# A change to a kernel

A Trainium2 kernel in raw Bass. Each change is traced through the code before it is run; then its result is given, and at the end why.

## The inputs

From the reference program:

~~~python
D_MODEL = 1024
BATCH = 1
SEQ = 1024
DEPTH = 1
CHUNK = 64
N_LEFT_CHUNKS = 8
BAND_CHUNKS = N_LEFT_CHUNKS + 1
BAND = BAND_CHUNKS * CHUNK
LEFT_PAD = N_LEFT_CHUNKS * CHUNK
MIX_WIDTH = D_MODEL
CONV_WIDTH = MIX_WIDTH // 2
ATTN_WIDTH = MIX_WIDTH - CONV_WIDTH
HEAD_DIM = 64
N_HEADS = ATTN_WIDTH // HEAD_DIM
CONV_GROUPS = 8
CONV_K = 3
REL_CLIP = 128
D_FF = -(-8 * D_MODEL // (3 * 256)) * 256
PROJ_WIDTH = 3 * CONV_WIDTH + 3 * ATTN_WIDTH
EPS = 1e-6
NEG_INF = -1e30
kernel_name = "hybrid_shortconv_chunkattn_sandwich_trunk"
_drawn_inputs = setup_inputs
def setup_inputs(seed: int = 0) -> dict:
    key = jax.random.key(seed)
    ks = jax.random.split(key, 14)
    f32 = jnp.float32
    def gain(k, n):
        return 1.0 + 0.1 * jax.random.normal(k, (DEPTH, n), f32)
    return {
        "x": jax.random.normal(ks[0], (BATCH, SEQ, D_MODEL), f32),
        "w_in": jax.random.normal(ks[1], (DEPTH, D_MODEL, PROJ_WIDTH), f32) * D_MODEL ** -0.5,
        "w_conv": jax.random.normal(ks[2], (DEPTH, CONV_WIDTH, CONV_K), f32) * CONV_K ** -0.5,
        "rel_bias": 0.5 * jax.random.normal(ks[3], (DEPTH, N_HEADS, 2 * REL_CLIP + 1), f32),
        "g_conv_out": gain(ks[4], CONV_WIDTH),
        "g_attn_out": gain(ks[5], ATTN_WIDTH),
        "w_out": jax.random.normal(ks[6], (DEPTH, MIX_WIDTH, D_MODEL), f32) * MIX_WIDTH ** -0.5,
        "g_pre_mix": gain(ks[7], D_MODEL),
        "g_post_mix": gain(ks[8], D_MODEL),
        "g_pre_ffn": gain(ks[9], D_MODEL),
        "g_post_ffn": gain(ks[10], D_MODEL),
        "w_ffn_in": jax.random.normal(ks[11], (DEPTH, D_MODEL, 2 * D_FF), f32) * D_MODEL ** -0.5,
        "w_ffn_out": jax.random.normal(ks[12], (DEPTH, D_FF, D_MODEL), f32) * D_FF ** -0.5,
    }
def setup_inputs(seed=0):
    import zlib
    import numpy as np
    out = dict(_drawn_inputs(seed))
    spreads = {}
    factors = {}
    for name, (base, spread) in spreads.items():
        noise = np.random.default_rng([zlib.crc32(name.encode()), seed]).standard_normal(out[name].shape)
        drawn = base * np.exp(spread * noise) if base else spread * noise
        out[name] = __import__('jax').numpy.asarray(drawn.astype(out[name].dtype))
    for name, factor in factors.items():
        out[name] = (out[name] * factor).astype(out[name].dtype)
    return out
~~~

## The kernel

This version passes the check below. Parts that the changes do not touch are left out, as marked.

~~~python
from contextlib import ExitStack, contextmanager
import concourse.bass as bass
from concourse import mybir
F32 = mybir.dt.float32
F32R = mybir.dt.float32r
I32 = mybir.dt.int32
ALU = mybir.AluOpType
ACT = mybir.ActivationFunctionType
P = 128
EPS = 1e-6
NEG = -1e30
class Chain:
    def __init__(self, engine, sem):
        self.engine, self.sem, self.count, self.base = engine, sem, 0, 0
# ... lines 15 to 20 left out
        before = self.count
# ... lines 22 to 26 left out
def trunk_layer(nc, x, w_in, w_conv, rel_bias, g_conv_out, g_attn_out, w_out, g_pre_mix, g_post_mix,
                g_pre_ffn, g_post_ffn, w_ffn_in, w_ffn_out, out):
    _, SEQ, D = x.shape
    _, CONV, TAPS = w_conv.shape
    _, HEADS, REL = rel_bias.shape
    ATTN = g_attn_out.shape[1]
    FF = w_ffn_out.shape[1]
    HD = ATTN // HEADS
    CLIP = (REL - 1) // 2
    CHUNK = 64
    LEFT = 8 * CHUNK
    NT = SEQ // P
    KT = D // P
    PAIRS = HEADS // 2
    UNITS = 2 * NT
    BAND = LEFT + P
    STEPS = NT + 1
    HALF = SEQ // 2
    NF = FF // P
    assert CONV // P == PAIRS and NT == 8 and KT == 8 and HD == 64 and D == SEQ == 1024 and NF == 22
    FIRST = 2
    OUT0 = FIRST + 5 * (PAIRS - 1) + 3
    PASSES = [(0, 1, 2), (3, 4, 5), (6, 7)]
    ROWS = [0, 1, 2, 4, 5, 6, 7, 3] + [3, 7, 6, 5, 0, 1, 2, 4] + [4, 2, 1, 0, 3, 7, 6, 5]
# ... lines 51 to 54 left out
    OPS = 7
    PLAIN = 2
    ROUNDS = NF - PLAIN
# ... lines 58 to 62 left out
    RING = 6
    SLOTS = 12
# ... lines 65 to 77 left out
    with ctx:
        def sb(name, shape, dt=F32):
            return ctx.enter_context(nc.sbuf_tensor(name, shape, dt))
        def sem(name):
            return ctx.enter_context(nc.semaphore(name))
        hT = sb("hT", [P, 2, KT, SEQ], F32R)
# ... lines 84 to 91 left out
        ident = sb("ident", [P, P])
# ... lines 93 to 96 left out
        lsum = sb("lsum", [P, UNITS])
        osq = sb("osq", [P, UNITS])
        omax = sb("omax", [P, 1])
        o_raw = sb("o_raw", [P, NT, P])
        o_eps = sb("o_eps", [P, UNITS])
# ... lines 102 to 113 left out
        psum = ctx.enter_context(nc.psum_tensor("psum", [P, 4 * 1024], F32))
        PP = [psum[:, n * 1024:(n + 1) * 1024] for n in range(4)]
        def row(n, width=SEQ, at=0):
            return arena[:, n * SEQ + at:n * SEQ + at + width]
        yT = 0
        BIAS = 8
        QN, KN = 13, 14
        V_ROWS = (18, 3, 15, 7)
        CV, CU, CR = 19, 20, 21
# ... lines 123 to 125 left out
        s_sb = [misc[:, n * BAND:(n + 1) * BAND] for n in range(2)] + [row(n, BAND) for n in (16, 17)]
        pT = [misc[:, (2 + n) * BAND:(3 + n) * BAND] for n in range(2)]
        turned = misc[:, :].rearrange("p (h b) -> p h b", b=BAND)
        ext = row(CR, ERW)[0:HEADS, :]
        relb = row(CU, REL)[0:HEADS, :]
        o_turned = row(16, P, BAND)
        JUNK = CV
        GPRE = 15
        def row_r(n):
            return arena_r[:, n * SEQ:(n + 1) * SEQ]
        first_w = [(row_r(13), row_r(14)), (row_r(16), row_r(17))]
        v_raw = [raw[:, 0, :], raw[:, 1, :], misc[:, 0:SEQ], misc[:, SEQ:2 * SEQ]]
        def v_weights(part, k):
            return ws[:, k // 2, part, k % 2 * 512:(k % 2 + 1) * 512]
# ... lines 140 to 146 stand in the diff
        junk_out = misc[:, 2 * SEQ:2 * SEQ + 512].bitcast(mybir.dt.bfloat16)
        T34, T12 = 0, 8
        even_h, odd_h = [[hT[:, part, :, :].rearrange("p k (m e s) -> p k m e s", e=2, s=P)[:, :, :, e, :]
                          for part in range(2)] for e in range(2)]
        t34 = [arena_r[:, T34 * SEQ:(T34 + KT) * SEQ].rearrange("p (k m a s) -> p k m a s", k=KT, a=2, s=P)[:, :, :, part, :]
               for part in range(2)]
        t12 = arena_r[:, T12 * SEQ:(T12 + 8) * SEQ].rearrange("p (b a k c) -> p b a k c", b=2, a=2, k=KT)
# ... lines 154 to 170 left out
        def out_op(c, part):
            slot = c % SLOTS
# ... lines 173 to 181 left out
        BANK = [psum[:, n * 512:(n + 1) * 512] for n in range(4)]
# ... lines 183 to 222 left out
        def out_slot(c):
            return ((0, 2, 1, 3), (3, 1, 2, 0), (0, 2, 1, 3))[c // KT][c % 4]
# ... lines 225 to 251 left out
        proj_free = sem("proj_free")
# ... lines 253 to 258 left out
        half_free = [sem(f"half_free{n}") for n in range(2)]
# ... lines 260 to 263 left out
        exp_done = sem("exp_done")
        pT_psum = sem("pT_psum")
        pT_act = sem("pT_act")
        pT_dve = sem("pT_dve")
        o_psum = sem("o_psum")
        o_copied = sem("o_copied")
        o_back = sem("o_back")
        o_sq = sem("o_sq")
        o_ready = sem("o_ready")
        tile_free = sem("tile_free")
# ... lines 274 to 277 left out
        conv_var = sem("conv_var")
# ... lines 279 to 283 left out
        conv_norm = sem("conv_norm")
        conv_mixed = sem("conv_mixed")
        oT_psum = sem("oT_psum")
        oT_read = sem("oT_read")
# ... lines 288 to 342 left out
        out_stored = [sem(f"out_stored{n}") for n in range(4)]
        last_stored = sem("last_stored")
        dve_seq = sem("dve_seq")
        block = ctx.enter_context(nc.Block())
        def keys(u):
# ... lines 348 to 354 stand in the diff
            return t * UNITS + u
        def tile(t, i):
            return t * NT + i
        def chunk(t, j):
# ... lines 359 to 370 stand in the diff
                sp.dma_start(raw[:, slot, :].rearrange("p (k n) -> p k n", k=KT) if len(src.shape) == 3
                             else raw[:, slot, :], src).then_inc(raw_landed[slot], 16)
            def free(g):
                sp.wait_ge(w_split, g - 1)
            def col(w, at):
# ... lines 376 to 400 left out
            for g in range(OUT0, FIN0):
# ... lines 402 to 404 left out
                if g == OUT0 + 4:
                    sp.wait_ge(o_psum, PAIRS * NT)
# ... lines 407 to 424 left out
            for c in range(CHUNKS):
                p, i = c // NP, c % NP
                to = raw_ring[c % RING]
# ... lines 428 to 598 left out
        def _(pe):
            mm = nc.tensor.matmul
            tr = nc.tensor.transpose
            def transpose_h(n, src):
                pe.wait_ge(h_ready, n + 1)
                for k in range(KT):
# ... lines 605 to 616 stand in the diff
                return last
            def scores(t, s):
                (first, n), start = keys(2 * s), scores_at(2 * s)
                for at, end in ((start, min(start + max(n, 256), 512)), (512, start + n)):
                    if at >= end:
                        continue
                    for n_pass, (qp, kp) in enumerate(((0, 0), (0, 1), (1, 0))):
                        for h in range(2):
                            heads = slice(h * HD, (h + 1) * HD)
                            last = mm(PP[h][:, at:end], q_parts[qp][heads, s * P:(s + 1) * P],
# ... lines 627 to 659 stand in the diff
                def fill(place):
                    for _ in range(fills[s][place]):
# ... lines 662 to 734 stand in the diff
                for i in range(NT):
                    last = mm(bank[:, 2 * i:2 * i + 2], row(CU, P, i * P), group[:, :], start=True, stop=True)
                return last
            def conv_norms(bank, first, n):
                for b in range(n):
                    last = tr(bank[:, b * P:(b + 1) * P], row(CR, P, (first + b) * P), ident[:, :])
                return last
            def values(i, steps, part):
                for j in steps:
# ... lines 744 to 748 left out
                    wp, hp = ((0, 0), (1, 0), (0, 1))[part]
                    for k in (2 * j, 2 * j + 1):
                        last = mm(v_bank(i), hT[:, hp, k, i * P:(i + 1) * P], v_weights(wp, k),
# ... lines 752 to 776 left out
            for i in range(2, NT):
# ... lines 778 to 781 left out
                for part in (HIGH, LOW_W, LOW_H):
                    last = values(i, range(4), part)
# ... lines 784 to 796 left out
            def down(c, first, last_k):
                tiles, slot = PASSES[c // KT], out_slot(c)
                for n, tile in enumerate(tiles):
                    pair = PP[out_pair(tile)]
# ... lines 801 to 803 left out
                    for a, wp in ((hi, 0), (hi, 1), (lo, 0)):
                        for half in range(2):
                            last = mm(pair[:, half * 512:(half + 1) * 512], a, ws[:, slot, wp, half * 512:(half + 1) * 512],
                                      start=(first is not None and a is hi and wp == 0), stop=(last_k and a is lo))
                    if last_k and n < len(tiles) - 1:
                        last.then_inc(y_psum, 1)
                last.then_inc(chunk_used, 1)
            before = {10: 0, 12: 1, 13: 2, 19: 3, 21: 4, 23: 5}
            for c in range(len(PASSES) * KT):
# ... lines 813 to 824 left out
                    if i == 5:
                        pe.wait_ge(t_first, 4)
                        pe.wait_ge(e_copied, 3)
                    transpose_h(NT + i, YS[i % 3])
# ... lines 829 to 835 stand in the diff
                    conv_stats(PP[3]).then_inc(conv_stat, 1)
                if c == 6:
                    pe.wait_ge(conv_rs, PAIRS)
                    conv_norms(PP[3], 0, NT).then_inc(conv_norm, 1)
# ... lines 840 to 845 stand in the diff
                        pe.wait_ge(mix_done, 1)
                    if p == 1 and n >= 1:
                        pe.wait_ge(y_copied, n)
                    if p == 2 and n == 0:
# ... lines 850 to 854 left out
            def first_tiles(c, at, end):
                if at == 0:
                    pe.wait_ge(w_split, FIN0 + c + 1)
                for k in range(KT):
                    project(ffn_slot(c), k, c, ((at, end),), end == SEQ)
# ... lines 860 to 878 left out
            def multiply(n, i, free=()):
# ... lines 880 to 883 left out
                bank = BANK[(0, 1, 2, 0, 3, 2, 3)[i]]
                fresh_bank = i not in (3, 6)
                for k in range(4):
                    for w, part in ((hi, 0), (hi, 1), (lo, 0)):
                        last = mm(blocks(bank), w[:, k * P:(k + 1) * P], b_operand(i, part, k),
# ... lines 889 to 903 left out
            def out_tile(c, n, at=0, end=512, spare=False):
                p, i = c // NP, c % NP
                bank = out_bank(5, 0) if spare else out_bank(p, n)
                (ah, al), (bh, bl) = out_op(c, 0), out_op(c, 1)
                for a, b in ((ah, bh), (ah, bl), (al, bh)):
                    fresh_bank = c == CHUNKS - BY_TILE if spare else i == 0 and p < OPS - 1
                    last = mm(bank[:, at:end], a[:, n * P:(n + 1) * P], b[:, at:end],
# ... lines 911 to 929 left out
            for n, at, end in ((0, 0, 512), (1, 0, 512), (2, 0, 512), (3, 0, 256), (3, 256, 512)):
                if at > 0:
                    pe.wait_ge(q11_made, 1)
                for c in range(CHUNKS - BY_TILE, CHUNKS):
                    if n == 0:
                        pe.wait_ge(out_split, 2 * c + 2)
                    last = out_tile(c, n, at, end, at > 0)
                last.then_inc(f_psum, 1)
        @block.scalar
        def _(act):
            go = nc.scalar.activation
# ... lines 941 to 955 left out
            def high_hT(n):
                act.wait_ge(hT_psum, n + 1)
                for src, dst in h_parts(0, n):
                    last = go(dst, src, ACT.Copy)
                last.then_inc(hT_hi, 1)
# ... lines 961 to 963 left out
            def high_v(j):
                act.wait_ge(v_landed[j], 16)
                go(ws[:, j, 0, :], v_raw[j], ACT.Copy).then_inc(v_hi, 1)
            def copy_v(i):
# ... lines 968 to 970 left out
                go(v_tile(i), v_bank(i), ACT.Copy).then_inc(v_copied, 1)
            def high_first_w(g):
                act.wait_ge(raw_landed[g], 16)
                go(first_w[g][0], raw[:, g, :], ACT.Copy).then_inc(w_hi, 1)
# ... lines 975 to 985 left out
            high(FIRST, 0, 0, None)
            high(FIRST + 1, 1, 1, None)
            act.wait_ge(bias_landed, 32)
            for h in range(4):
                go(bias[:, (4 + h) * BAND:(5 + h) * BAND], turned[:, h, ::-1], ACT.Copy).then_inc(bias_turned, 1)
            scale = HD ** -0.5
            act.wait_ge(chunk_used, 1)
            go(q_parts[0], PP[1], ACT.Copy, scale=scale).then_inc(qk_high, 1)
            act.wait_ge(chunk_used, 2)
            go(k_parts[0], PP[2], ACT.Copy).then_inc(qk_high, 1)
            def exp(t, u):
                act.wait_ge(biased, unit(t, u) + 1)
# ... lines 998 to 1009 stand in the diff
                    act.wait_ge(o_sq, unit(t, u))
                go(sq_junk[:, :], o_raw[:, u // 2, (u % 2) * HD:(u % 2 + 1) * HD], ACT.Square,
                   scale=HD ** -0.5, accum_out=osq[:, u:u + 1]).then_inc(o_sq, 1)
            def read_half(g, dst, half):
                at = half * HALF
                if half:
# ... lines 1016 to 1022 stand in the diff
                read_half(chunk(t, HC), CV, half)
            def high_in(g):
                high(g, g % 2, g % 2, g - 1)
            def high_q(t):
                act.wait_ge(scores_psum, t * NT + NT)
                for half in range(2):
                    act.wait_ge(half_free[half], chunk(t, Q) - FIRST + 1)
                go(q_parts[0], row(QN), ACT.Copy, scale=scale).then_inc(qk_high, 1)
            def high_k(t):
                for half in range(2):
# ... lines 1033 to 1094 stand in the diff
                   crs[:, :].rearrange("p (g o) -> p g o", o=1).broadcast_to([P, 16, HD]), ACT.Copy
                   ).then_inc(conv_rs, 1)
            def square_conv(t):
                for half in range(2):
                    act.wait_ge(half_free[half], chunk(t, BG) - FIRST + 1)
                go(row(CU), row(CV), ACT.Square).then_inc(conv_sq, 1)
            def split_out_w(c):
                g = OUT0 + LOAD[c]
                act.wait_ge(raw_landed[g % 2], (g // 2) * 16 + 16)
                act.wait_ge(chunk_used, OUT0 - 1 if c < 2 else OUT0 if c == 2 else OUT0 + 2 if c == 3 else OUT0 + c - 3)
                go(ws[:, out_slot(c), 0, :], raw[:, g % 2, :], ACT.Copy).then_inc(w_hi, 1)
            def split_out_a(c):
                if c < 2:
                    hi, src = first_a(c)[0], row(yT + ROWS[c], 3 * P)
                else:
                    hi, src = hT[:, 0, ROWS[c], :], row(yT + ROWS[c])
                    act.wait_ge(chunk_used, OUT0)
                if c == 6:
                    act.wait_ge(oT_read, PAIRS)
                if c == 7:
                    act.wait_ge(mix_done, 1)
                go(hi, src, ACT.Copy).then_inc(a_hi, 1)
            def split_rest(r):
                go(hT[:, 0, r, 3 * P:], row(yT + r, 5 * P, 3 * P), ACT.Copy).then_inc(a_hi, 1)
# ... lines 1119 to 1123 left out
            def copy_y(i):
# ... lines 1125 to 1130 left out
                pair = i % 4 if i < 6 else i - 4
                go(row(YS[i % 3]), PP[pair], ACT.Copy).then_inc(y_copied, 1)
# ... lines 1133 to 1139 left out
            def copy_even(m):
# ... lines 1141 to 1144 left out
                for half in range(1 if banks_for_h(n)[1] == 512 else 2):
                    width = SEQ if banks_for_h(n)[1] == 512 else 512
                    at = banks_for_h(n)[0] + half * banks_for_h(n)[1]
                    last = go(EVEN[m][:, half * 512:half * 512 + width], psum[:, at:at + width], ACT.Copy)
# ... lines 1149 to 1278 left out
        def _(dve):
            chain = Chain(dve, dve_seq)
            ts, tt, stt = nc.vector.tensor_scalar, nc.vector.tensor_tensor, nc.vector.scalar_tensor_tensor
# ... lines 1282 to 1288 left out
            def low(n_hi, slot, raw_slot):
                dve.wait_ge(w_hi, n_hi)
                tt(ws[:, slot, 1, :], raw[:, raw_slot, :], ws[:, slot, 0, :].bitcast(F32),
                   ALU.subtract).then_inc(w_split, 1)
# ... lines 1293 to 1299 left out
            def low_hT(n):
# ... lines 1301 to 1307 left out
                for (src, dst), (_, hi) in zip(h_parts(1, n), h_parts(0, n)):
                    last = tt(dst, src, hi.bitcast(F32), ALU.subtract)
                last.then_inc(hT_done, 1)
            dve.wait_ge(gpre_landed, 16)
            def norm_x(n):
                dve.wait_ge(x_rs, n + 1)
                stt(row(n), row(n), xrs[:, n:n + 1], row(GPRE), ALU.mult, ALU.mult).then_inc(h_ready, 1)
# ... lines 1315 to 1326 left out
            nc.vector.memset(gate[:, :], 0.0).then_inc(tile_free, 1)
            dve.wait_ge(qk_high, 2)
            scale = HD ** -0.5
            stt(q_parts[1], PP[1], scale, q_parts[0].bitcast(F32), ALU.mult, ALU.subtract).then_inc(proj_free, 1)
            tt(k_parts[1], PP[2], k_parts[0].bitcast(F32), ALU.subtract).then_inc(proj_free, 1)
            dve.wait_ge(proj_free, 2)
            nc.vector.memset(nmax[:, :], 0.0).then_inc(qk_ready, 2)
            dve.wait_ge(bias_ready, 2)
            def add_bias(t, u):
                (_, n), at = keys(u), scores_at(u)
                dve.wait_ge(scores_psum, t * NT + u // 2 + 1)
                if unit(t, u) >= 1:
                    dve.wait_ge(biased, unit(t, u))
                nc.vector.memset(gate[:, :], 0.0)
                head = 2 * t + u % 2
                chain(nc.vector.tensor_tensor_reduce(
                    out=s_sb[u % 4][:, 0:n], in0=PP[u % 2][:, at:at + n],
# ... lines 1344 to 1358 stand in the diff
            def conv_mix(t, part):
                half = 512 * part
                dve.wait_ge(conv_norm, 2 * t + part + 1)
                stt(row(t, 512, half), PP[2][:, 0:512], cur[:, 3:4], row(CV, 512, half), ALU.mult, ALU.mult
                    ).then_inc(conv_mixed, 1)
            def tap(n):
                if n == 0:
                    chain(ts(row(CV), cu[:, 0:SEQ], cur[:, 0:1], None, ALU.mult))
                else:
                    chain(stt(row(CV), cu[:, n:n + SEQ], cur[:, n:n + 1], row(CV), ALU.mult, ALU.add))
            def read_half(t, j, half):
                g, at = chunk(t, j), half * HALF
                if half:
                    dve.wait_ge(chunk_used, g + 1)
                else:
                    dve.wait_ge(half_used, g - FIRST + 1)
                if j == CG:
                    if half == 0:
                        dve.wait_ge(half_free[0], g - FIRST)
                        dve.wait_ge(half_free[1], g - FIRST)
                        nc.vector.memset(cu[:, 0:TAPS - 1], 0.0)
# ... lines 1380 to 1386 stand in the diff
            def low_q(t):
                dve.wait_ge(qk_high, t * 2 + 3)
                stt(q_parts[1], row(QN), scale, q_parts[0].bitcast(F32), ALU.mult, ALU.subtract).then_inc(qk_ready, 1)
            def low_k(t):
# ... lines 1391 to 1470 stand in the diff
            def o_scale(t):
                dve.wait_ge(o_rs, t)
                tt(row(CR).rearrange("p (u d) -> p u d", d=HD),
                   o_raw[:, :, :].rearrange("p i (h d) -> p (i h) d", h=2),
                   rst[:, :].rearrange("p (u o) -> p u o", o=1).broadcast_to([P, UNITS, HD]),
                   ALU.mult).then_inc(o_ready, 1)
                dve.wait_ge(o_ready, t)
            def o_finish(t, pair):
                dve.wait_ge(oT_psum, t)
                ts(row(t + PAIRS - 1), pair, cur[:, 4:5], None, ALU.mult
                   ).then_inc(oT_read, 1)
                dve.wait_ge(oT_read, t)
            def split_out_w(c):
                g = OUT0 + LOAD[c]
                low(g + 1, out_slot(c), g % 2)
            def split_out_a(c):
                dve.wait_ge(a_hi, c + 1)
                if c < 2:
                    (hi, lo), src = first_a(c), row(yT + ROWS[c], 3 * P)
                else:
                    (hi, lo), src = [hT[:, part, ROWS[c], :] for part in range(2)], row(yT + ROWS[c])
                tt(lo, src, hi.bitcast(F32), ALU.subtract).then_inc(a_split, 1)
            def split_rest(r):
                dve.wait_ge(a_hi, KT + r + 1)
                hi, lo = [hT[:, part, r, 3 * P:] for part in range(2)]
                tt(lo, row(yT + r, 5 * P, 3 * P), hi.bitcast(F32), ALU.subtract).then_inc(a_split, 1)
# ... lines 1497 to 1503 stand in the diff
                chain(stt(y, y, yrs[:, i:i + 1], GPM, ALU.mult, ALU.mult))
                dve.wait_ge(xr_landed[i % 4], 16 * (i // 4) + 16)
                tt(xs, y, xs, ALU.add).then_inc(x2_ready, 1)
            def norm_x2(i):
                dve.wait_ge(x2_rs, i + 1)
                stt(row(YS[i % 3]), row(XS[i % 4]), x2rs[:, i:i + 1], GPF, ALU.mult, ALU.mult
                    ).then_inc(h_ready, 1)
            def first_t(m):
# ... lines 1512 to 1514 left out
                chain(tt(t1, h_psum(n, 0), EVEN[m][:, 0:512], ALU.subtract))
# ... lines 1516 to 1530 left out
            def conv_last_stats(_):
                dve.wait_ge(conv_stat, PAIRS)
                ts(var[:, :], PP[3][:, 0:16], 1.0 / HD, EPS, ALU.mult, ALU.add).then_inc(conv_var, 1)
            def conv_last(_):
                dve.wait_ge(conv_norm, 2 * LAST + 1)
                stt(row(PAIRS - 1), PP[3], cur[:, 3:4], row(CV), ALU.mult, ALU.mult).then_inc(mix_done, 1)
# ... lines 1537 to 1783 left out
~~~

## The check

Each version is built for the chip and then run in the instruction-level simulator with its race detector on. The run must end, and the outputs must be finite and agree with the reference within bounds. A version can fail by a data race, a semaphore race, a deadlock, NaN or inf, wrong values, a read of memory that it has not written, or a refusal by the build. The simulator fills memory that was never written with NaN and refuses most reads of bytes that still belong to an earlier tile. The race detector takes semaphore waits and drains, with what follows from them, as order. Queue order serves between TensorE's matmuls and transposes, except in the row-tile case below; on another engine it does not order a compute instruction's write after an earlier compute instruction's read, whatever the distance. It also counts as data races, when nothing orders them, two engines on one PSUM bank and 32-partition quadrant, reads included; two matmuls from different row tiles of one tiling mode into one bank and quadrant; and two Pool instructions in which different Q7 cores both read or both write the same 16 partitions, the cores being counted from each operand's start partition. A wait on an engine's compute instruction covers its earlier compute instructions. Most reads of SBUF or PSUM bytes last written under another tensor's name are refused, padding included.

## Change 1, to the kernel above

~~~diff
--- before.py
+++ after.py
@@ -140,7 +140,7 @@
         def v_tile(i, at=0, width=512):
             return row(V_ROWS[i // 2], width, i % 2 * 512 + at)
         def v_bank(i):
-            return PP[3][:, i % 2 * HALF:(i % 2 + 1) * HALF]
+            return PP[3][:, (i + 1) % 2 * HALF:((i + 1) % 2 + 1) * HALF]
         YS, XS, ODD = (16, 19, 12), (13, 14, 17, 18), 21
         EVEN = [row(20), row(15), row(20), o_raw[:, :, :].rearrange("p i c -> p (i c)")]
         GPM, GPF = [misc[:, n * SEQ:(n + 1) * SEQ] for n in range(2)]
@@ -348,7 +348,7 @@
             i = u // 2
             first = max(0, i - LEFT // P)
             return first, (i - first + 1) * P
-        OUT_AT, BACK_AT = 768, 896
+        OUT_AT, BACK_AT = 256, 384
         def scores_at(u):
             return 128 if keys(u)[1] == BAND else 0
         def unit(t, u):
@@ -359,12 +359,21 @@
             return FIRST + 1 + 5 * t + j
         HC, CG, BG, Q, K = -1, 0, 1, 2, 3
         LAST = PAIRS - 1
-        FILLS = [[(1, 2, 2)] + [(2, 2)] * 6 + [(2, 3), (2, 1, 1, 2)]] * 2 + [
-            [(1, 2, 2)] + [(2, 2)] * 4 + [(2, 1)] * 2 + [(1, 2), (2, 1, 1, 2)],
-            [(1, 1, 1)] + [(1, 1)] * 7 + [(1, 1, 1, 0)]]
+        FILLS = [[(4,)] * NT + [(4, 2, 2)]] * 2 + [[(4,)] * NT + [(2, 1, 1)], [(4,)] + [(2,)] * NT]
         def pieces_ahead(t, s):
             return sum(sum(map(sum, fills)) for fills in FILLS[:t]) + sum(map(sum, FILLS[t][:s]))
-        CONV_AT = {(5, 0): "stats", (7, 1): 0, (8, 0): 1}
+        def half_bank(g, half):
+            return PP[2 if half and (g - FIRST) % 5 == 0 else 3][:, HALF:SEQ]
+        def pT_block(u, j):
+            h = u % 2
+            if u < 2:
+                at = 2048 + h * P
+            elif j < 4:
+                at = 2048 + h * 512 + j * P
+            else:
+                at = 3072 + h * P
+            return psum[:, at:at + P]
+        OT_BANKS = psum[:, 2560:3584]
         @block.sync
         def _(sp):
             def load(slot, src):
@@ -605,12 +614,12 @@
                     to = h_psum(n, k // 4)[:, k % 4 * P:(k % 4 + 1) * P]
                     last = tr(to, row(src)[:, k * P:(k + 1) * P], ident[:, :])
                 last.then_inc(hT_psum, 1)
-            def project(slot, k, pair, columns=((0, HALF), (HALF, SEQ)), signal=True):
+            def project(slot, k, pair, columns=((0, HALF), (HALF, SEQ)), signal=True, to=None):
                 parts = first_w[-1 - slot] if slot < 0 else [ws[:, slot, part, :] for part in range(2)]
                 w = [part[:, k * P:(k + 1) * P] for part in parts]
                 for wp, hp in ((0, 0), (0, 1), (1, 0)):
                     for at, end in columns:
-                        last = mm(PP[pair][:, at:end], w[wp], hT[:, hp, k, at:end],
+                        last = mm(PP[pair][:, at:end] if to is None else to, w[wp], hT[:, hp, k, at:end],
                                   start=(k == 0 and (wp, hp) == (0, 0)), stop=(k == KT - 1 and wp == 1))
                 if k == KT - 1 and signal:
                     last.then_inc(chunk_used, 1)
@@ -627,33 +636,49 @@
                                       k_parts[kp][heads, first * P + at - start:first * P + end - start],
                                       start=n_pass == 0, stop=n_pass == 2)
                 last.then_inc(scores_psum, 1)
-            def transpose_p(u):
-                _, n = keys(u)
-                for j in range(n // P):
-                    last = tr(PP[2][:, j * P:(j + 1) * P], s_sb[u % 4][:, j * P:(j + 1) * P], ident[:, :])
-                last.then_inc(pT_psum, 1)
+            def transpose_p(t, i):
+                n = keys(2 * i)[1] // P
+                for u in (2 * i, 2 * i + 1):
+                    for j in range(min(n, 4)):
+                        last = tr(pT_block(u, j), s_sb[u % 4][:, j * P:(j + 1) * P], ident[:, :])
+                if n <= 4:
+                    last.then_inc(pT_psum, 1)
+                if i > 0:
+                    turn_back(t, i - 1)
+                if n > 4:
+                    for u in (2 * i, 2 * i + 1):
+                        last = tr(pT_block(u, 4), s_sb[u % 4][:, 4 * P:5 * P], ident[:, :])
+                    last.then_inc(pT_psum, 1)
             def times_v(t, i):
                 first, n = keys(2 * i)
                 for j in range(n // P):
                     for h in range(2):
-                        last = mm(PP[2][h * HD:(h + 1) * HD, OUT_AT:OUT_AT + P], v_tile(first + j, t * P + h * HD, HD),
+                        last = mm(PP[3][h * HD:(h + 1) * HD, OUT_AT:OUT_AT + P], v_tile(first + j, t * P + h * HD, HD),
                                   pT[h][:, j * P:(j + 1) * P], start=(j == 0), stop=(j == n // P - 1))
                 last.then_inc(o_psum, 1)
             def turn_back(t, i):
                 pe.wait_ge(o_copied, tile(t, i) + 1)
-                tr(PP[2][:, BACK_AT:BACK_AT + P], o_turned, ident[:, :]).then_inc(o_back, 1)
+                tr(PP[3][:, BACK_AT:BACK_AT + P], o_turned, ident[:, :]).then_inc(o_back, 1)
             def piece(q):
                 g, half, kk = FIRST + q // 8, q % 8 // 4, q % 4
                 if kk == 0:
                     pe.wait_ge(w_split, g + 1)
                     if g == FIRST:
                         pe.wait_ge(v_copied, NT - 1 + half)
+                        if half:
+                            pe.wait_ge(proj_free, 2)
+                    elif half:
+                        pe.wait_ge(half_free[0], g - FIRST + (0 if (g - FIRST) % 5 == 0 else 1))
                     else:
-                        pe.wait_ge(half_free[half], g - FIRST)
+                        pe.wait_ge(half_free[0 if (g - FIRST) % 5 == 1 else 1], g - FIRST)
                 for k in (2 * kk, 2 * kk + 1):
-                    last = project(g % 2, k, 3, ((half * HALF, (half + 1) * HALF),), half == 1)
+                    last = project(g % 2, k, 3, ((half * HALF, (half + 1) * HALF),), half == 1, half_bank(g, half))
                 if kk == 3 and half == 0:
                     last.then_inc(half_used, 1)
+            def output(t, i):
+                copied(t, i)
+                pe.wait_ge(tile_free, tile(t, i) + 1)
+                times_v(t, i)
             def step(t, s):
                 fills = FILLS[t]
                 todo = iter(range(8 + pieces_ahead(t, s), 8 + pieces_ahead(t, s + 1)))
@@ -662,73 +687,53 @@
                         piece(next(todo))
                 if s == 0:
                     pe.wait_ge(qk_ready, t * 2 + 2)
+                if s > 1:
+                    output(t, s - 2)
                 if s < NT:
                     if t == 0 and s == 0:
                         pe.wait_ge(proj_free, 2)
                     else:
                         pe.wait_ge(biased, unit(t, 2 * s))
                     scores(t, s)
-                if s == 0:
-                    fill(0)
-                    fill(1)
-                    if t > 0:
+                if s > 0:
+                    pe.wait_ge(exp_done, unit(t, 2 * s))
+                    if s == 1:
+                        pe.wait_ge(half_free[1], 5 * t + 1)
+                    if s == 1 and t > 0:
+                        pe.wait_ge(conv_mixed, 2 * t)
+                    if s == 2 and t > 0:
+                        pe.wait_ge(oT_read, t)
+                    if s == 6 and t < LAST:
+                        pe.wait_ge(conv_var, t + 1)
+                    if s == NT and t < LAST:
+                        pe.wait_ge(conv_mixed, 2 * t + 1)
+                    transpose_p(t, s - 1)
+                    if s == 1 and t > 0:
                         pe.wait_ge(tile_free, tile(t, 0) + 1)
-                        transpose_o(t, 2)
-                    fill(2)
-                    return
-                u = 2 * (s - 1)
-                for h in range(2):
-                    pe.wait_ge(exp_done, unit(t, u + h) + 1)
-                    if u + h > 0:
-                        copied(t, u + h - 1)
-                        conv_read(t, s, h)
-                        if h == 0:
-                            pe.wait_ge(tile_free, tile(t, s - 2) + 1)
-                        elif u > 0:
-                            pe.wait_ge(o_copied, tile(t, s - 2) + 1)
-                    elif t > 0:
-                        pe.wait_ge(oT_read, t)
-                    transpose_p(u + h)
-                    if u > 0 and h == 0:
-                        times_v(t, s - 2)
-                    if u > 0 and h == 1:
-                        turn_back(t, s - 2)
-                    conv = CONV_AT.get((s, h)) if t < LAST else None
-                    if conv is None:
-                        fill(h)
-                        continue
-                    piece(next(todo))
-                    copied(t, u + h)
-                    if conv == "stats":
+                        transpose_o(t, OT_BANKS)
+                fill(0)
+                if t < LAST and s in (5, 7, 8):
+                    copied(t, s - 1)
+                    if s == 5:
                         pe.wait_ge(conv_sq, t + 1)
                         conv_stats(PP[2]).then_inc(conv_stat, 1)
                     else:
                         pe.wait_ge(conv_rs, t + 1)
-                        conv_norms(PP[2], 4 * conv, 4).then_inc(conv_norm, 1)
-                    for _ in range(fills[s][h] - 1):
-                        piece(next(todo))
+                        conv_norms(PP[2], 4 * (s - 7), 4).then_inc(conv_norm, 1)
                 if s == NT:
-                    copied(t, u + 1)
-                    pe.wait_ge(tile_free, tile(t, s - 1) + 1)
-                    times_v(t, s - 1)
-                    fill(2)
-                    turn_back(t, s - 1)
-                    fill(3)
-            def copied(t, u):
-                pe.wait_ge(pT_act, unit(t, u) + 1)
-                if u >= 8:
-                    pe.wait_ge(pT_dve, t * 8 + u - 7)
-            def conv_read(t, s, h):
-                if t == LAST:
-                    return
-                if (s, h) == (5, 1):
-                    pe.wait_ge(conv_var, t + 1)
-                if (s, h) in ((8, 0), (8, 1)):
-                    pe.wait_ge(conv_mixed, 2 * t + 1 + h)
-            def transpose_o(t, pair):
+                    output(t, NT - 1)
+                    if t < LAST:
+                        fill(1)
+                        turn_back(t, NT - 1)
+                        fill(2)
+            def copied(t, i):
+                pe.wait_ge(pT_act, tile(t, i) + 1)
+                if i >= 4:
+                    pe.wait_ge(pT_dve, t * 4 + i - 3)
+            def transpose_o(t, bank):
                 pe.wait_ge(o_ready, t)
                 for i in range(NT):
-                    last = tr(PP[pair][:, i * P:(i + 1) * P], row(CR, P, i * P), ident[:, :])
+                    last = tr(bank[:, i * P:(i + 1) * P], row(CR, P, i * P), ident[:, :])
                 last.then_inc(oT_psum, 1)
             def conv_stats(bank):
                 pe.wait_ge(consts_made, 5)
@@ -829,7 +834,7 @@
                 if c == 2:
                     for half in range(2):
                         pe.wait_ge(half_free[half], OUT0 - FIRST)
-                    transpose_o(PAIRS, 3)
+                    transpose_o(PAIRS, PP[3])
                 if c == 3:
                     pe.wait_ge(oT_read, PAIRS)
                     pe.wait_ge(conv_sq, PAIRS)
@@ -840,6 +845,8 @@
                 pe.wait_ge(w_split, OUT0 + LOAD[c] + 1)
                 pe.wait_ge(a_split, min(c, KT - 1) + 1 if ROWS[c] > 1 or c < 2 else KT + 2)
                 def begin(n, p=p):
+                    if p == 0 and n == 1:
+                        turn_back(LAST, NT - 1)
                     if p == 0 and n == 2:
                         pe.wait_ge(tile_free, PAIRS * NT + 1)
                     if p == 1 and n == 0:
@@ -998,12 +1005,12 @@
                 _, n = keys(u)
                 go(s_sb[u % 4][:, 0:n], s_sb[u % 4][:, 0:n], ACT.Exp, bias=nmax[:, u % 4:u % 4 + 1],
                    accum_out=lsum[:, u:u + 1]).then_inc(exp_done, 1)
-            def read_pT(t, u):
-                _, n = keys(u)
-                act.wait_ge(pT_psum, unit(t, u) + 1)
-                if u % 2 == 0 and tile(t, u // 2):
-                    act.wait_ge(o_psum, tile(t, u // 2))
-                go(pT[u % 2][:, 0:min(n, 512)], PP[2][:, 0:min(n, 512)], ACT.Copy).then_inc(pT_act, 1)
+            def read_pT(t, i):
+                n = min(keys(2 * i)[1], 512)
+                act.wait_ge(pT_psum, tile(t, i) + 1)
+                src = psum[:, 2048:2048 + 2 * P].rearrange("p (h x) -> p h x", h=2) if i == 0 else \
+                    PP[2].rearrange("p (h x) -> p h x", h=2)[:, :, 0:n]
+                go(turned[:, 2:4, 0:n], src, ACT.Copy).then_inc(pT_act, 1)
             def square_o(t, u):
                 act.wait_ge(tile_free, tile(t, u // 2) + 2)
                 if unit(t, u):
@@ -1016,7 +1023,7 @@
                     act.wait_ge(chunk_used, g + 1)
                 else:
                     act.wait_ge(half_used, g - FIRST + 1)
-                go(row(dst, HALF, at), PP[3][:, at:at + HALF], ACT.Copy).then_inc(half_free[half], 1)
+                go(row(dst, HALF, at), half_bank(g, half), ACT.Copy).then_inc(half_free[half], 1)
             def read_hc(t, half):
                 if t > 0:
                     act.wait_ge(conv_mixed, 2 * t - 1 + half)
@@ -1033,62 +1040,54 @@
                     act.wait_ge(half_free[half], chunk(t, K) - FIRST + 1)
                 go(k_parts[0], row(KN), ACT.Copy).then_inc(qk_high, 1)
             def step(t, s):
-                u = 2 * (s - 1)
                 more = t < LAST
                 if s == 0:
+                    if t > 0:
+                        read_hc(t, 0 if t == LAST else 1)
+                    exp(t, 0)
+                    exp(t, 1)
                     if more:
                         high_in(chunk(t, BG))
-                    exp(t, 0)
-                    exp(t, 1)
                     return
-                read_pT(t, u)
+                if more and s in (5, 6):
+                    read_half(chunk(t, Q), QN, s - 5)
+                if more and s in (7, 8):
+                    read_half(chunk(t, K), KN, s - 7)
+                if not more and s == 1:
+                    read_hc(LAST, 1)
+                if more and s == NT:
+                    high_q(t)
+                read_pT(t, s - 1)
                 if s < NT:
                     exp(t, 2 * s)
-                if more and s == 7:
-                    spread_conv(t)
+                    exp(t, 2 * s + 1)
                 if s == 2:
                     high_in(chunk(t, Q if more else BG))
                 if more and s == 4:
                     high_in(chunk(t, K))
-                if more and s == 5:
-                    read_half(chunk(t, Q), QN, 0)
                 if more and s == 6:
-                    read_half(chunk(t, Q), QN, 1)
-                if more and s == 7:
-                    read_half(chunk(t, K), KN, 0)
-                if more and s == 8:
-                    read_half(chunk(t, K), KN, 1)
-                    high_q(t)
+                    high_in(chunk(t + 1, HC))
+                if more and s == NT:
+                    high_k(t)
                 if not more and s == 6:
                     split_out_w(0)
-                if not more and s == 8:
+                if not more and s == NT:
+                    split_out_a(0)
                     split_out_w(1)
-                read_pT(t, u + 1)
-                if s < NT:
-                    exp(t, 2 * s + 1)
-                if more and s == 6:
-                    high_in(chunk(t + 1, HC))
-                if more and s == 8:
-                    high_k(t)
-                    high_in(chunk(t + 1, CG))
-                if t < LAST - 1 and s == 8:
-                    read_hc(t + 1, 0)
-                if u > 0:
-                    square_o(t, u - 2), square_o(t, u - 1)
-                if not more and s == 1:
-                    read_hc(LAST, 1)
+                if s > 1:
+                    square_o(t, 2 * s - 4), square_o(t, 2 * s - 3)
                 if more and s == 4:
                     square_conv(t)
-                if not more and s == 8:
-                    split_out_a(0)
+                if more and s == 6:
+                    spread_conv(t)
+                if more and s == NT:
+                    high_in(chunk(t + 1, CG))
+                if t < LAST - 1 and s == NT:
+                    read_hc(t + 1, 0)
+                if not more and s == NT:
+                    split_out_a(1)
                 if s == NT:
-                    square_o(t, u), square_o(t, u + 1)
-                if t < LAST - 1 and s == 8:
-                    read_hc(t + 1, 1)
-                if t == LAST - 1 and s == 8:
-                    read_hc(LAST, 0)
-                if not more and s == 8:
-                    split_out_a(1)
+                    square_o(t, 2 * s - 2), square_o(t, 2 * s - 1)
             def spread_conv(t):
                 act.wait_ge(conv_factors, t + 1)
                 go(row(CR).rearrange("p (g d) -> p g d", d=HD),
@@ -1344,15 +1343,16 @@
                     in1=bias[:, (head + 1) * BAND - n:(head + 1) * BAND], scale=1.0, scalar=-3e38,
                     op0=ALU.add, op1=ALU.max, accum_out=omax[:, :]))
                 ts(nmax[:, u % 4:u % 4 + 1], omax[:, :], -1.0, None, ALU.mult).then_inc(biased, 1)
-            def read_pT(t, u):
-                dve.wait_ge(pT_psum, unit(t, u) + 1)
-                nc.vector.tensor_copy(pT[u % 2][:, 512:BAND], PP[2][:, 512:BAND]).then_inc(pT_dve, 1)
+            def read_pT(t, i):
+                dve.wait_ge(pT_psum, tile(t, i) + 1)
+                nc.vector.tensor_copy(turned[:, 2:4, 512:BAND], psum[:, 3072:3328].rearrange("p (h x) -> p h x", h=2)
+                                      ).then_inc(pT_dve, 1)
             def copy_o(t, i):
                 dve.wait_ge(o_psum, tile(t, i) + 1)
-                nc.vector.tensor_copy(o_turned, PP[2][:, OUT_AT:OUT_AT + P]).then_inc(o_copied, 1)
+                nc.vector.tensor_copy(o_turned, PP[3][:, OUT_AT:OUT_AT + P]).then_inc(o_copied, 1)
             def read_o(t, i):
                 dve.wait_ge(o_back, tile(t, i) + 1)
-                nc.vector.tensor_copy(o_raw[:, i, :], PP[2][:, BACK_AT:BACK_AT + P]).then_inc(tile_free, 1)
+                nc.vector.tensor_copy(o_raw[:, i, :], PP[3][:, BACK_AT:BACK_AT + P]).then_inc(tile_free, 1)
             def conv_stats_read(t):
                 dve.wait_ge(conv_stat, t + 1)
                 ts(var[:, :], PP[2][:, 0:16], 1.0 / HD, EPS, ALU.mult, ALU.add).then_inc(conv_var, 1)
@@ -1380,7 +1380,7 @@
                     out = cu[:, TAPS - 1 + at:TAPS - 1 + at + HALF]
                 else:
                     out = row(CV, HALF, at)
-                tt(out, PP[3][:, at:at + HALF], row(CV, HALF, at), ALU.mult).then_inc(half_free[half], 1)
+                tt(out, half_bank(g, half), row(CV, HALF, at), ALU.mult).then_inc(half_free[half], 1)
                 dve.wait_ge(half_free[half], g - FIRST + 1)
             def low_in(g):
                 low(g + 1, g % 2, g % 2)
@@ -1391,80 +1391,73 @@
                 dve.wait_ge(qk_high, t * 2 + 4)
                 tt(k_parts[1], row(KN), k_parts[0].bitcast(F32), ALU.subtract).then_inc(qk_ready, 1)
             def step(t, s):
-                u = 2 * (s - 1)
                 more = t < LAST
-                if s < NT:
-                    add_bias(t, 2 * s)
                 if s == 0:
+                    add_bias(t, 0)
                     add_bias(t, 1)
-                    if t > 0:
-                        o_scale(t)
                     if more:
                         low_in(chunk(t, BG))
                     if t > 0:
-                        o_finish(t, PP[2])
+                        o_scale(t)
+                    return
+                if more and s in (1, 2):
+                    read_half(t, CG, s - 1)
+                if more and s in (3, 4):
+                    read_half(t, BG, s - 3)
+                if more and s == 6:
+                    conv_stats_read(t)
+                if more and s == NT:
+                    conv_mix(t, 0)
+                if not more and s in (3, 5):
+                    read_half(t, CG, (s - 3) // 2)
+                if not more and s == 7:
+                    read_half(t, BG, 0)
+                if s > 1:
+                    copy_o(t, s - 2)
+                if s < NT:
+                    add_bias(t, 2 * s)
+                    add_bias(t, 2 * s + 1)
+                if s > 4:
+                    read_pT(t, s - 1)
+                if s > 1:
+                    read_o(t, s - 2)
+                if s == 1:
+                    if t > 0:
+                        o_finish(t, OT_BANKS)
                     chain(nc.vector.tensor_copy(cur[:, :], params[:, t, :]))
-                    return
-                if u > 0:
-                    copy_o(t, s - 2)
-                if u >= 8:
-                    read_pT(t, u)
-                if s < NT:
-                    add_bias(t, 2 * s + 1)
-                if s == 2:
-                    if more:
-                        read_half(t, CG, 1)
-                    low_in(chunk(t, Q if more else BG))
+                if more and s == 2:
+                    tap(0), tap(1), tap(2)
                 if more and s == 3:
-                    tap(2)
-                    read_half(t, BG, 0)
-                if more and s == 4:
-                    read_half(t, BG, 1)
-                if more and s == 5:
-                    conv_stats_read(t)
-                if more and s == 8:
-                    conv_mix(t, 1)
-                    low_q(t)
-                if not more and s == 6:
-                    tap(1)
-                if not more and s == 8:
-                    low(OUT0 + 2, out_slot(1), 1)
-                if u > 0:
-                    read_o(t, s - 2)
-                if u + 1 >= 8:
-                    read_pT(t, u + 1)
-                if more and s == 1:
-                    read_half(t, CG, 0)
-                if more and s == 2:
-                    tap(0), tap(1)
+                    low_in(chunk(t, Q))
                 if more and s == 4:
                     low_in(chunk(t, K))
                 if more and s == 6:
                     low_in(chunk(t + 1, HC))
-                if more and s == 7:
-                    conv_mix(t, 0)
-                if more and s == 8:
-                    low_k(t)
-                    low_in(chunk(t + 1, CG))
-                if not more and s == 3:
-                    read_half(t, CG, 0)
+                if not more and s == 2:
+                    low_in(chunk(t, BG))
                 if not more and s == 5:
-                    read_half(t, CG, 1)
                     tap(0)
                 if not more and s == 6:
-                    tap(2)
+                    tap(1), tap(2)
+                if not more and s == 7:
                     low(OUT0 + 1, out_slot(0), 0)
-                if not more and s == 7:
-                    read_half(t, BG, 0)
-                if not more and s == 8:
+                if s < NT:
+                    return
+                if more:
+                    low_q(t)
+                    low_k(t)
+                    conv_mix(t, 1)
+                    low_in(chunk(t + 1, CG))
+                else:
                     split_out_a(0)
-                if s == 8:
-                    copy_o(t, s - 1)
-                    read_o(t, s - 1)
-                    chain(stt(o_eps[:, :], lsum[:, :], EPS, lsum[:, :], ALU.mult, ALU.mult))
-                    o_norm(t + 1)
-                if not more and s == 8:
+                    low(OUT0 + 2, out_slot(1), 1)
+                copy_o(t, NT - 1)
+                if not more:
+                    read_half(LAST, BG, 1)
                     split_out_a(1)
+                read_o(t, NT - 1)
+                chain(stt(o_eps[:, :], lsum[:, :], EPS, lsum[:, :], ALU.mult, ALU.mult))
+                o_norm(t + 1)
             def o_norm(t):
                 dve.wait_ge(o_sq, t * UNITS)
                 tt(o_eps[:, :], o_eps[:, :], osq[:, :], ALU.add).then_inc(o_var, 1)
@@ -1497,7 +1490,6 @@
             for t in range(PAIRS):
                 for s in range(STEPS):
                     step(t, s)
-            read_half(LAST, BG, 1)
             def norm_y(i):
                 dve.wait_ge(y_rs, i + 1)
                 y, xs = row(YS[i % 3]), row(XS[i % 4])
~~~

### Trace

1. Hunks in diff order.
- `v_bank`: even i moves to bank 7 (columns 3584-4095), odd i to bank 6 (3072-3583).
- `OUT_AT, BACK_AT = 256, 384`: output and turned tile move into PP[3], bank 6.
- `FILLS`, `half_bank`, `pT_block`, `OT_BANKS`: new schedule. `half_bank` is bank 5 for an HC half 1, else bank 7. `pT_block` uses bank 4, banks 4/5, or bank 6 for block 4. `OT_BANKS = psum[:, 2560:3584]` is banks 5 and 6.
- `project(..., to=)`: explicit target.
- PE `transpose_p`, `times_v`, `turn_back`, `piece`, `output`, `step`, `copied`, `transpose_o`: both heads at once, new waits.
- Out projection: `transpose_o(PAIRS, PP[3])`; `turn_back(LAST, NT-1)` in `begin`.
- ACT `read_pT`, `read_half`, `step`: one pT read per tile, moved reads and splits.
- DVE `read_pT`, `copy_o`, `read_o`, `read_half`, `step`: same banks; `o_finish(t, OT_BANKS)` at s = 1; last BG half moved inside.

2. `v_bank`. The last values are i=6 in bank 7 and i=7 in bank 6. `piece` for g == FIRST, half 0, targets bank 7 and waits `v_copied` 7, which covers i=0..6. Half 1 targets bank 5 and waits `proj_free` 2, after both reads of PP[2]. The waits for i=0 and 1 are left out, so nothing is concluded on them.

3. FILLS counts. t=0 and t=1: 8*4+8 = 40 pieces each; t=2: 32+4 = 36; t=3: 4+16 = 20. With the 8 initial pieces the sum is 144 = 18 chunks, and OUT0-FIRST = 18. At t=0 CG runs at s=0,1, BG at 2,3, Q at 4,5, K at 6,7, the next HC at 8. The counts agree.

4. Can bank 7 be overwritten before it is read? CG half 0 waits `half_free[0]` >= 5t+1, the HC half 0 read. Other half 0 pieces wait `half_free[1]` >= g-FIRST, the previous chunk's half 1. A non-HC half 1 waits `half_free[0]` >= g-FIRST+1. All are the needed reads. ACT and DVE both increment these semaphores: DVE's `read_half` for CG first waits both at g-FIRST, and the PE waits order the rest, so each value has one meaning.

5. HC half 1 in bank 5. For t=0 and 1 it runs in `fill(1)` at s=8, after `output(t, NT - 1)` has passed `copied(t, 7)`. For t=3 it runs at s=0. Before pT or o transposes touch bank 5, s == 1 waits `half_free[1]` >= 5t+1. ACT does that read at (t,0) for t=1 and 2, or at (3,1) ahead of `read_pT`. No cycle appears.

6. Bank 4. Stats at s=5 follow `copied(t,4)`; s=6 waits `conv_var` t+1 before `transpose_p`. Norms at s=7 follow `copied(t,6)`; s=8 waits `conv_mixed` 2t+1; the second norms are covered by `conv_mixed` 2t in the next t at s=1. These reads are guarded.

7. Bank 6 within one t. Take s=5: `times_v(t,3)` waits `tile_free` tile(t,3)+1, so `read_o(t,2)` is over. `turn_back(t,3)` waits `o_copied`, then block 4 of tile 4 is written in the same bank. Can DVE's `read_o(t,3)` overlap those writes? DVE runs `read_pT(t,4)` first, whose wait on `pT_psum` comes after the block 4 transposes, so `read_o` starts later. At s=6 `copied(t,4)` waits `pT_dve`, again before `times_v`. This holds to s=8.

8. Scores and s_sb. At s, `add_bias` overwrites buffers last read by `transpose_p(t, s-2)`, which stands before `scores(t,s)` on PE; its wait on `scores_psum` covers them. `scores` waits `biased` 16t+2s, and transposes wait `exp_done` 16t+2s. Ordered.

9. Bank 6 across the t boundary. At t=1, s=1, PE runs `transpose_o(t, OT_BANKS)`, writing columns 2560-3583. Blocks i=4..7 fill bank 6 entirely. DVE reads it in `o_finish(1, OT_BANKS)`, after `dve.wait_ge(oT_psum, t)`, and signals `oT_read`. Who waits for `oT_read` before the next PE write to bank 6?
- The only PE wait on it in the attention steps is `if s == 2 and t > 0: pe.wait_ge(oT_read, t)`, just before `transpose_p(t, 1)`.
- At s=2, though, PE begins with `if s > 1: output(t, s - 2)`, hence `times_v(1,0)`, which writes PP[3] columns 256-383 = psum 3328-3455. That is inside the range `o_finish` reads, and it is also the same bank.

10. Could another wait order it? `output(1,0)` waits `pT_act` >= tile(1,0)+1 = 9, from ACT's `read_pT(1,0)`, itself after `pT_psum` 9; PE signals that before `transpose_o`, and ACT waits on nothing from `o_finish`. `pT_dve` is not waited for, since i=0 < 4. `tile_free` >= 9 is met by the initial increment and the eight `read_o(0,*)`, all before `o_scale(1)`. Between `transpose_o` and `output`, PE runs `fill(0)`: CG half 1 waits `half_free[0]` >= 7, given by DVE's `read_half(1, CG, 0)` at the top of step 1, before the two `add_bias` calls and `o_finish`. Its `w_split` wait is met earlier too. The later `biased` wait at s=2 stands after `output`. Nothing orders `o_finish`'s read before `times_v`'s write.

11. Is it also a bank conflict? The Trainium skill's PSUM page says TensorE writing while VectorE reads one bank and quadrant raises an error with no arbitration, so guarding must go by bank. Both accesses span all partitions here, so the two are in conflict even before the shared bytes matter. The same holds for t=2 and 3.

12. Remaining places. `begin` for p=0, n=1 does `turn_back(LAST,7)`, waiting `o_copied` 32; DVE's `copy_o(3,7)` precedes `read_o`, and n=2 then waits `tile_free` 33. ACT's squares 14 and 15 come after `split_out_a(1)`, so DVE's `split_out_a(1)` is not stuck behind them. No deadlock. The placement of `first_a` is left out. ACT's `turned[:, 2:4, 0:n]` is exactly pT[0] and pT[1], fp32, two heads from PSUM; legal.

13. Weighing. The t=0 steps show no cycle or uninitialised read. The first fault met is at t=1, s=2: DVE's `o_finish` read of bank 6 against PE's `times_v(1,0)` write, with the `oT_read` wait placed after that write. The race detector is expected to report it whatever the timing; damaged values would be a consequence. The forecast is a data race.

Verdict before the run: it fails with a data race (chance of passing: 5 in 100).

### Result

The version failed with a data race.

~~~text
PsumBankConflict: PSUM bank conflict (core 0): PE WRITE(psum) and the earlier DVE READ(psum) both use PSUM bank 6, partitions 0-31, and nothing orders them: the earlier instruction is DVE instruction #154 and engine PE is only synchronized with DVE instructions through #145.
Prior Instruction I-7199 : DVE TensorScalarPtr wait:S[oT_psum]>=1 out=[dt.float32@arena_set+4096:[[22528, 128], [1, 1024]]] in=[dt.float32@psum_set+2560:[[4096, 128], [1, 1024]], dt.float32@cur_set+4:[[5, 128], [1, 1]]] op0=AluOpType.mult reverse0=False op1=AluOpType.bypass reverse1=False apply_transpose=False is_tensor_scalar_addr=False is_scalar_tensor_tensor=False is_tensor_tensor_scan=False negate_second_output=False  update:S[oT_read]++1
Current Instruction I-2204 :  PE Matmult wait:S[tile_free]>=9 out=[dt.float32@psum_set+3328:[[4096, 64], [1, 128]]] in=[dt.float32@misc_set+1280:[[2560, 128], [1, 128]], dt.float32@arena_set+18560:[[22528, 128], [1, 64]]] start_tensor_calc=True stop_tensor_calc=True tile_size=(128, 64) tile_position=(0, 0) 
~~~

## Trying a fix

Steps 9 and 10 found it: DVE #154 is `o_finish`, reading psum 2560-3583; PE's matmul at 3328, with `S[tile_free]>=9`, is `times_v(1, 0)`. PE is synchronized only through #145. The moved `oT_read` wait must precede `output(t, s - 2)`, where bank 6 is first rewritten.

~~~diff
--- before.py
+++ after.py
@@ -688,4 +688,6 @@
                 if s == 0:
                     pe.wait_ge(qk_ready, t * 2 + 2)
+                if s == 2 and t > 0:
+                    pe.wait_ge(oT_read, t)
                 if s > 1:
                     output(t, s - 2)
@@ -702,6 +704,4 @@
                     if s == 1 and t > 0:
                         pe.wait_ge(conv_mixed, 2 * t)
-                    if s == 2 and t > 0:
-                        pe.wait_ge(oT_read, t)
                     if s == 6 and t < LAST:
                         pe.wait_ge(conv_var, t + 1)
~~~

PE now holds `times_v(t, 0)` until `o_finish` has read banks 5 and 6, for t = 1, 2 and 3; `transpose_p(t, 1)` stays behind the same wait. DVE reaches `o_finish` from scores and transposes that PE issues by s = 1, so no cycle appears, and no count changes. The remaining risk is a second fault that the first hid, in the conv reads, the out projection or left-out lines; the printed guards otherwise look complete. Chance of passing: 80 in 100.

The patched version passed the check.

The run confirms the moved wait and shows no deadlock and no second fault in the simulator; the patched version was not run on a chip. The patch cures the fault: `times_v(t, 0)` now starts after `o_finish` has read banks 5 and 6. The overlap of that read with `times_v(t, 0)` was the fault. As the PE queue is in order, the patch also gives up its overlap with `scores(t, 2)`, which writes other banks and was allowed. The change's bank layout and schedule otherwise stay.

## Why change 1 failed

The deciding rule comes from the check's text: two engines on one PSUM bank and quadrant need an order, reads included. In the kernel before the change, the `oT_read` wait stood ahead of the first `transpose_p`, and `times_v` came later, so every PE write to `PP[2]` after `transpose_o` was behind it. A chip is exposed too: such an overlap raises a collision error and corrupts reads, with no arbitration. Whether the two overlap in time there is not run.

The trace in hindsight. The forecast was right. Steps 9 and 10 decided it: the write range, the late `oT_read` wait and the `tile_free` wait already met.

Step 5 is false where it says of HC half 1 for t=0 and 1 that "it runs in `fill(1)` at s=8": the last `FILLS` entry is (4, 2, 2), so `fill(1)` holds only two of its four pieces and `fill(2)`, after `turn_back`, the other two. Its conclusion stands.

Step 2 left the waits for the first values open, and step 12 the placement of `first_a`; both rest on left-out lines. The pass of the patched version settles both for the simulator.

To carry over. When a PSUM result moves to a bank that another tile's output also uses, find the first PE write after the reader to each bank and quadrant that it reads, and check that a wait which covers the read stands before that write, not merely before a later one in the same step.
